# Output projection regrouped: weight units of two full-width row chunks, and attention partial sums held in four PSUM banks

A Trainium2 kernel in raw Bass, reviewed for correctness before it was run.

## The reference

~~~python
import jax, jax.numpy as jnp
from jax import lax
import numpy as np
D_MODEL = 1024
BATCH = 1
SEQ = 512
DEPTH = 2
ATT_WIDTH = D_MODEL // 2
ATT_HEADS = 8
HEAD_DIM = ATT_WIDTH // ATT_HEADS
Q_BLOCK = 128
GMLP_WIDTH = D_MODEL // 4
GMLP_GROUPS = 4
GMLP_GROUP_DIM = GMLP_WIDTH // GMLP_GROUPS
CHUNK = 128
CONV_WIDTH = D_MODEL // 4
CONV_GROUPS = 4
CONV_K = 3
MIX_WIDTH = ATT_WIDTH + GMLP_WIDTH + CONV_WIDTH
SPLIT_SIZES = (ATT_WIDTH, ATT_WIDTH, ATT_WIDTH, ATT_HEADS,
               GMLP_WIDTH, GMLP_WIDTH,
               CONV_WIDTH, CONV_WIDTH, CONV_WIDTH)
IN_COLS = sum(SPLIT_SIZES)
PEER_HEADS = 8
N_KEYS = 128
N_EXPERTS = N_KEYS * N_KEYS
PEER_TOPK = 16
D_KEY = 256
D_HALF = D_KEY // 2
PEER_CHUNK = 128
EPS = 1e-6
kernel_name = "hybrid_fox_gmlp_conv_peer"
def rmsnorm(x, g):
    x32 = x.astype(jnp.float32)
    y = x32 * lax.rsqrt(jnp.mean(x32 * x32, axis=-1, keepdims=True) + EPS)
    return (y * g.astype(jnp.float32)).astype(x.dtype)
def forgetting_attention(q, k, v, cum_logf):
    Bn, S, H, dh = q.shape
    nq = S // Q_BLOCK
    scale = dh ** -0.5
    kh = k.transpose(0, 2, 1, 3)
    vh = v.transpose(0, 2, 1, 3)
    Fk = cum_logf.transpose(0, 2, 1)
    qb = q.reshape(Bn, nq, Q_BLOCK, H, dh).transpose(1, 0, 3, 2, 4)
    Fq = Fk.reshape(Bn, H, nq, Q_BLOCK).transpose(2, 0, 1, 3)
    key_pos = jnp.arange(S)
    def block(args):
        q_blk, fq_blk, i = args
        q_pos = i * Q_BLOCK + jnp.arange(Q_BLOCK)
        logits = jnp.einsum('bhqd,bhkd->bhqk', q_blk, kh).astype(jnp.float32) * scale
        logits = logits + fq_blk[..., :, None] - Fk[..., None, :]
        mask = key_pos[None, :] <= q_pos[:, None]
        logits = jnp.where(mask, logits, -1e30)
        p = jax.nn.softmax(logits, axis=-1).astype(vh.dtype)
        return jnp.einsum('bhqk,bhkd->bhqd', p, vh)
    out = lax.map(block, (qb, Fq, jnp.arange(nq)))
    return out.transpose(1, 0, 3, 2, 4).reshape(Bn, S, H * dh)
def chunked_gmlp(zu, zv, sgu_g, w_spatial, b_spatial):
    Bn, S, _ = zu.shape
    u = jax.nn.gelu(zu)
    v = jax.nn.gelu(zv).reshape(Bn, S, GMLP_GROUPS, GMLP_GROUP_DIM)
    v = rmsnorm(v, sgu_g.reshape(GMLP_GROUPS, GMLP_GROUP_DIM))
    v = v.reshape(Bn, S // CHUNK, CHUNK, GMLP_GROUPS, GMLP_GROUP_DIM)
    tril = jnp.tril(jnp.ones((CHUNK, CHUNK), dtype=bool))
    w = jnp.where(tril[None], w_spatial, jnp.zeros_like(w_spatial))
    mixed = jnp.einsum('gts,bcsgd->bctgd', w, v) + b_spatial.T[:, :, None]
    return u * mixed.reshape(Bn, S, GMLP_WIDTH)
def causal_shift(x, n):
    return jnp.pad(x, ((0, 0), (n, 0), (0, 0)))[:, :x.shape[1], :]
def short_gated_conv(h_in, gate_b, gate_c, conv_w):
    z = gate_c * h_in
    y = conv_w[0] * causal_shift(z, 2) + conv_w[1] * causal_shift(z, 1) + conv_w[2] * z
    return gate_b * y
def peer_ffn(h, w_query, sub_keys, expert_u, expert_v):
    Bn, S, D = h.shape
    T = Bn * S
    ht = h.reshape(T, D)
    q = (ht @ w_query).reshape(T, PEER_HEADS, D_KEY)
    s1 = jnp.einsum('thd,kd->thk', q[..., :D_HALF], sub_keys[0]).astype(jnp.float32)
    s2 = jnp.einsum('thd,kd->thk', q[..., D_HALF:], sub_keys[1]).astype(jnp.float32)
    v1, i1 = lax.top_k(s1, PEER_TOPK)
    v2, i2 = lax.top_k(s2, PEER_TOPK)
    cand = (v1[..., :, None] + v2[..., None, :]).reshape(T, PEER_HEADS, PEER_TOPK * PEER_TOPK)
    sc, ci = lax.top_k(cand, PEER_TOPK)
    e_idx = (jnp.take_along_axis(i1, ci // PEER_TOPK, axis=-1) * N_KEYS
             + jnp.take_along_axis(i2, ci % PEER_TOPK, axis=-1))
    gate = jax.nn.softmax(sc, axis=-1).astype(h.dtype)
    nc = T // PEER_CHUNK
    def chunk(args):
        xc, ec, gc = args
        a = jnp.einsum('chkd,cd->chk', expert_u[ec], xc)
        w = jax.nn.gelu(a) * gc
        return jnp.einsum('chk,chkd->cd', w, expert_v[ec])
    out = lax.map(chunk, (ht.reshape(nc, PEER_CHUNK, D),
                          e_idx.reshape(nc, PEER_CHUNK, PEER_HEADS, PEER_TOPK),
                          gate.reshape(nc, PEER_CHUNK, PEER_HEADS, PEER_TOPK)))
    return out.reshape(Bn, S, D)
def setup_inputs(seed: int = 0) -> dict:
    key = jax.random.key(seed)
    ks = jax.random.split(key, 16)
    f32 = jnp.float32
    nrm = lambda k, shp: jax.random.normal(k, shp, dtype=f32)
    return {
        "x": nrm(ks[0], (BATCH, SEQ, D_MODEL)),
        "norm1_g": 1.0 + 0.05 * nrm(ks[1], (DEPTH, D_MODEL)),
        "w_in": nrm(ks[2], (DEPTH, D_MODEL, IN_COLS)) * D_MODEL ** -0.5,
        "b_forget": 3.0 + 0.5 * nrm(ks[3], (DEPTH, ATT_HEADS)),
        "sgu_norm_g": 1.0 + 0.05 * nrm(ks[4], (DEPTH, GMLP_WIDTH)),
        "w_spatial": nrm(ks[5], (DEPTH, GMLP_GROUPS, CHUNK, CHUNK)) * CHUNK ** -0.5,
        "b_spatial": 1.0 + 0.1 * nrm(ks[6], (DEPTH, GMLP_GROUPS, CHUNK)),
        "conv_w": nrm(ks[7], (DEPTH, CONV_K, CONV_WIDTH)) * CONV_K ** -0.5,
        "mix_norm_g": 1.0 + 0.05 * nrm(ks[8], (DEPTH, MIX_WIDTH)),
        "w_out": nrm(ks[9], (DEPTH, MIX_WIDTH, D_MODEL)) * MIX_WIDTH ** -0.5,
        "norm2_g": 1.0 + 0.05 * nrm(ks[10], (DEPTH, D_MODEL)),
        "w_query": nrm(ks[11], (DEPTH, D_MODEL, PEER_HEADS * D_KEY)) * D_MODEL ** -0.5,
        "sub_keys": nrm(ks[12], (DEPTH, 2, N_KEYS, D_HALF)) * D_HALF ** -0.5,
        "expert_u": nrm(ks[13], (DEPTH, N_EXPERTS, D_MODEL)) * D_MODEL ** -0.5,
        "expert_v": nrm(ks[14], (DEPTH, N_EXPERTS, D_MODEL)) * PEER_HEADS ** -0.5,
        "final_g": 1.0 + 0.05 * nrm(ks[15], (D_MODEL,)),
    }
def reference(x, norm1_g, w_in, b_forget, sgu_norm_g, w_spatial, b_spatial, conv_w,
              mix_norm_g, w_out, norm2_g, w_query, sub_keys, expert_u, expert_v, final_g):
    Bn, S, _ = x.shape
    split_at = [int(s) for s in np.cumsum(SPLIT_SIZES)[:-1]]
    for l in range(DEPTH):
        h = rmsnorm(x, norm1_g[l])
        z = h @ w_in[l]
        zq, zk, zv, zf, gu, gv, c_in, c_b, c_c = jnp.split(z, split_at, axis=-1)
        logf = jax.nn.log_sigmoid((zf + b_forget[l]).astype(jnp.float32))
        cum_logf = jnp.cumsum(logf, axis=1)
        shp = (Bn, S, ATT_HEADS, HEAD_DIM)
        o_att = forgetting_attention(zq.reshape(shp), zk.reshape(shp), zv.reshape(shp), cum_logf)
        o_gmlp = chunked_gmlp(gu, gv, sgu_norm_g[l], w_spatial[l], b_spatial[l])
        o_conv = short_gated_conv(c_in, c_b, c_c, conv_w[l])
        g = mix_norm_g[l]
        mixed = jnp.concatenate([
            rmsnorm(o_att, g[:ATT_WIDTH]),
            rmsnorm(o_gmlp, g[ATT_WIDTH:ATT_WIDTH + GMLP_WIDTH]),
            rmsnorm(o_conv, g[ATT_WIDTH + GMLP_WIDTH:]),
        ], axis=-1)
        x = x + mixed @ w_out[l]
        h2 = rmsnorm(x, norm2_g[l])
        x = x + peer_ffn(h2, w_query[l], sub_keys[l], expert_u[l], expert_v[l])
    return rmsnorm(x, final_g)
_drawn_inputs = setup_inputs
def setup_inputs(seed=0):
    import zlib
    import numpy as np
    out = dict(_drawn_inputs(seed))
    spreads = {}
    factors = {}
    for name, (base, spread) in spreads.items():
        noise = np.random.default_rng([zlib.crc32(name.encode()), seed]).standard_normal(out[name].shape)
        drawn = base * np.exp(spread * noise) if base else spread * noise
        out[name] = __import__('jax').numpy.asarray(drawn.astype(out[name].dtype))
    for name, factor in factors.items():
        out[name] = (out[name] * factor).astype(out[name].dtype)
    return out
~~~

## The kernel before

This version passed the check below.

Parts that the change does not touch are left out, as marked.

~~~python
from contextlib import ExitStack
from itertools import accumulate
import concourse.bass as bass
from concourse import mybir
ALU = mybir.AluOpType
ACT = mybir.ActivationFunctionType
AX = mybir.AxisListType
F32 = mybir.dt.float32
BF16 = mybir.dt.bfloat16
U32 = mybir.dt.uint32
P = 128
HALF = P // 2
EPS = 1e-6
NEG = -3.0e38
MASKED = -1e30
COLS = 256
PAIR = 512
NBUF = 9
UNITBUF = 3
RING = 4
GROUP = 1
BODY = 9
ACT_LAG, DVE_LAG, POOL_LAG = 5, 5, 10
ADD_AT = 1
NORM_STEPS = 12
GAP = 10
LEAST = 400
UNIT_LOAD = 1500
P_STEP, PV_STEP, OUT_STEP, AT_STEP, ATT_TAIL = 2, 4, 5, 6, 7
def trunk_kernel(nc, x_d, norm1_g, w_in, b_forget, sgu_g, w_spatial, b_spatial, conv_w, mix_g, w_out,
                 norm2_g, w_query, sub_keys, uv, final_g, out_d):
    L = norm1_g.shape[0]
    T, D = x_d.shape
    TILES = T // P
    DC = D // P
    H = b_forget.shape[1]
    AW = D // 2
    DH = AW // H
    GW = sgu_g.shape[1]
    GG = w_spatial.shape[2]
    GD = GW // GG
    CW = conv_w.shape[3] * P
    CC = CW // P
    AC = AW // P
    GC = GW // P
    KEYS = sub_keys.shape[3]
    NE = uv.shape[0] // L
    PH = w_query.shape[3] // 2 // P
    UNITS = 2 * PH
    K = 16
    SLOTS = PH * K
    HC = 2
    CHUNKS = PH // HC
    CS = HC * K
    SCALE = float(DH) ** -0.5
    O_Q, O_K, O_V = 0, AW, 2 * AW
    O_F = 3 * AW
    O_G = O_F + H
    O_C = O_G + 2 * GW
    runs = [[0], [1], list(range(2, TILES))], [list(range(a, a + 2)) for a in range(0, TILES, 2)]
    passes = [(l, tiles) for l in range(L) for tiles in runs[min(l, 1)]]
    NP = len(passes)
    MT = max(len(tiles) for _, tiles in passes)
    first_seq = [sum(len(tiles) for _, tiles in passes[:p]) for p in range(NP + 1)]
    tile_of = [t for _, tiles in passes for t in tiles]
    pass_of = [p for p, (_, tiles) in enumerate(passes) for t in tiles]
    def opens_layer(p):
        return p == 0 or passes[p - 1][0] != passes[p][0]
    def closes_layer(p):
        return p == NP - 1 or passes[p + 1][0] != passes[p][0]
    IN = (("G", 0), ("G", 1), ("CC", 0), ("CI", 0), ("CB", 0), ("V", 0), ("V", 1),
          ("Q", 0), ("Q", 1), ("K", 0), ("K", 1))
    N_OUT = D // COLS
    NQ = UNITS * P // COLS
    units = [("G", 0, 0), ("G", 0, 1), ("CC", 0, None), ("CI", 0, None), ("CB", 0, None)]
    units += [(name, 0, half) for name in "VQK" for half in range(2)]
    units += [("O", f, half) for half in (1, 0) for f in range(0, N_OUT, 2)]
    units += [("QY", c, half) for c in range(0, NQ, 2) for half in range(2)]
    NU = len(units)
    HALVES = len([u for u in units if u[0] != "O" and u[2] == 0])
    def token_major(name):
        return name in ("G", "V")
    def together(name, f, nt):
        return [(name, i) for i in range(nt)] if token_major(name) else [(name, f), (name, f + 1)]
    def turns_in(nt):
        order = []
        for name, f in IN:
            if name in ("CC", "CI", "CB"):
                order.append((name, f))
            elif f == 0:
                order += together(name, f, nt)
        return order
    OUT_PARTS = {"OC": (2, AC + GC, DC), "OG": (1, AC, AC + GC), "OA": (0, 0, AC)}
    out_order = [(name, f) for f in range(N_OUT) for name in ("OC", "OG")] + [("OA", f) for f in range(N_OUT)]
    def turns(p):
        nt = len(passes[p][1])
        order = [("T1", i, f) for i in range(nt) for f in range(2)] + [("ZF",)] + turns_in(nt) + [("GM",), ("CS",), ("GT",)]
        for s in range(nt * H + ATT_TAIL):
            order += [("S", s)] if s < nt * H else []
            order += [("P", s - P_STEP)] if P_STEP <= s < nt * H + P_STEP else []
            order += [("AT", s // H - 1)] if s >= H and s % H == AT_STEP else []
        order += out_order
        order += [("T2", i, f) for i in range(nt) for f in range(2)]
        return order + [("QY", c) for c in range(NQ)]
    place, at = {}, 0
    for p in range(NP):
        for key in turns(p):
            place[p, key] = at
            at += 1
    def turn(p, *key):
        return place[p, key]
    def unit_steps(nt):
        return 5 if nt > 1 else 3
    def out_steps(nt, name):
        return nt + 1 if name == "OA" else 1
    def tail_steps(nt):
        return 2 * unit_steps(nt) + 2
    def scores_at(p):
        return 2 * unit_steps(len(passes[p][1])) - 2 if p else 1
    def take_at(p):
        return 2 * unit_steps(len(passes[p][1])) - 2 if p else 2
    def steps_to_queries(p):
        nt = len(passes[p][1])
        return (2 * NORM_STEPS + 4 * nt + nt + len(IN) * unit_steps(nt) + 4 + 3 * (nt * H + ATT_TAIL)
                + N_OUT * sum(out_steps(nt, name) for name in OUT_PARTS))
    def step_weights(p):
        nt, tiles = len(passes[p][1]), passes[p][1]
        unit = [(2 * nt * DC * P - UNIT_LOAD) // unit_steps(nt)] * unit_steps(nt)
        w = [LEAST] * NORM_STEPS + [4 * P] * (2 * nt) + [LEAST] * GAP + [DC * P] * nt
        for _ in IN:
            w += unit
        w += [nt * GW, LEAST, LEAST, nt * GW]
        for s in range(nt * H + ATT_TAIL):
            keys = [(tiles[v // H] + 1) * P if 0 <= v < nt * H else 0 for v in (s, s - P_STEP, s - PV_STEP)]
            w += [2 * keys[0] + P, keys[1], keys[2]]
        for name, f in out_order:
            n = out_steps(nt, name)
            _, lo, hi = OUT_PARTS[name]
            w += [(nt * (hi - lo) * COLS - UNIT_LOAD * (hi - lo) // DC) // n] * n
        w += [LEAST] * NORM_STEPS + [4 * P] * (2 * nt) + [LEAST] * GAP
        for _ in range(NQ):
# ... lines 142 to 145 left out
    def pass_steps(p):
        return len(weights_of[p])
    sums_of = [list(accumulate(w)) for w in weights_of]
    def slots_of(p):
        return len(passes[p][1]) * SLOTS
    def first_slot(p):
        return first_seq[p] * SLOTS
    NSLOTS = first_slot(NP)
    def pace(p):
        if p <= 2 and len(passes[1][1]) == 1:
            split = (first_slot(2) - 20) * sums_of[1][-1] // (sums_of[1][-1] + sums_of[2][-1])
            return (0, split) if p == 1 else (split, first_slot(2) - 20)
        return first_slot(p - 1), first_slot(p) - 20
    def steps_done(n):
        total = pass_steps(0)
        for p in range(1, NP):
            a, b = pace(p)
            total += sum(v * (b - a) <= sums_of[p][-1] * min(max(n + 1 - a, 0), b - a) for v in sums_of[p])
        return total + max(n + 1 - first_slot(NP - 1), 0)
    def due(n):
        return steps_done(n) if n >= 0 else pass_steps(0)
    def route_at(r):
        seq = r // CHUNKS
        if seq in first_seq and r % CHUNKS == 0:
            return CS * r - 18, 2
        p = pass_of[seq]
# ... lines 172 to 181 left out
    with ctx:
        def sb(name, shape, dt=F32):
            return ctx.enter_context(nc.sbuf_tensor(name, shape, dt))
        def sem(name):
            return ctx.enter_context(nc.semaphore(name))
        banks = [ctx.enter_context(nc.psum_tensor(f"bank{n}", [P, 512], F32)) for n in range(RING)]
        heads = [ctx.enter_context(nc.psum_tensor(f"heads{n}", [P, 512], F32)) for n in range(2)]
        acc = [ctx.enter_context(nc.psum_tensor(f"acc{n}", [P, 512], F32)) for n in range(2)]
# ... lines 190 to 280 left out
        s_mask = sem("spatial_mask_done")
        s_unit = [sem(f"unit{n}_loaded") for n in range(UNITBUF)]
        s_wf = sem("forget_weights_loaded")
        s_half = sem("first_rows_multiplied")
        s_scored = sem("scores_in_psum")
        s_taken = sem("scores_taken")
# ... lines 287 to 317 left out
        s_out = sem("final_ready")
        s_st = [sem(f"stored{n}") for n in range(MT)]
        def wait_full(eng, p, *key):
            n = turn(p, *key)
            eng.wait_ge(full[n % RING], n // RING + 1)
            return banks[n % RING]
        def wait_free(eng, p, *key):
            n = turn(p, *key)
            if n >= RING:
                eng.wait_ge(free[n % RING], n // RING)
            return banks[n % RING]
        def is_full(ins, p, *key):
            ins.then_inc(full[turn(p, *key) % RING], 1)
        def is_free(ins, p, *key):
            ins.then_inc(free[turn(p, *key) % RING], 1)
        def wait_freed(eng, p, *key):
            n = turn(p, *key)
            eng.wait_ge(free[n % RING], n // RING + 1)
        def unit_no(p, *key):
            return p * NU + units.index(key)
        def wait_unit_used(eng, p, name, f, half):
            if name != "O" and half == 0:
                before = [u for u in units[:units.index((name, f, half))] if u[0] != "O" and u[2] == 0]
                eng.wait_ge(s_half, HALVES * p + len(before) + 1)
                return
            if name == "O":
                key = ("OA" if half == 0 else "OG", f + 1)
            else:
                key = (name, f) if half is None else together(name, f, len(passes[p][1]))[-1]
            n = turn(p, *key)
            eng.wait_ge(full[n % RING], n // RING + 1)
        def wait_unit(eng, p, *key):
            n = unit_no(p, *key)
            eng.wait_ge(s_unit[n % UNITBUF], 16 * (n // UNITBUF + 1))
            if key[2] is None:
                return wring[n % UNITBUF][:].rearrange("p (c n) -> p c n", c=DC)
            return wring[n % UNITBUF][:].rearrange("p (c n) -> p c n", c=DC // 2)
        squares_before = [4 * first_seq[p] for p in range(NP + 1)]
        def idle(n):
            for _ in range(n):
                yield 1
        def part(done, total, steps):
            return done * steps // total > (done - 1) * steps // total
        def all_steps(dense, last_norms):
            for p in range(NP):
                yield from dense(p)
            yield from last_norms(NP - 1)
        def advance(work, n, count):
            for _ in range(n):
                if next(work, None) is None:
                    return
                count[0] += 1
        block = ctx.enter_context(nc.Block())
        @block.sync
        def _(sp):
            def load_unit(p, name, f, half):
                l, n = passes[p][0], unit_no(p, name, f, half)
                if n >= UNITBUF:
                    wait_unit_used(sp, (n - UNITBUF) // NU, *units[(n - UNITBUF) % NU])
                if name == "O":
                    w, o = w_out, 0
                elif name == "QY":
                    w, o = w_query, 0
                else:
                    w, o = w_in, {"G": O_G, "CC": O_C + 2 * CW, "CI": O_C, "CB": O_C + CW, "V": O_V, "Q": O_Q, "K": O_K}[name]
                width = COLS if half is None else PAIR
                rows = slice(0, DC) if half is None else slice(half * DC // 2, (half + 1) * DC // 2)
                sp.dma_start(wring[n % UNITBUF][:].rearrange("p (c n) -> p c n", n=width),
                             w[l, :, rows, o + f * COLS:o + f * COLS + width]).then_inc(s_unit[n % UNITBUF], 16)
            def load_forget(p):
                if p:
                    m = turn(p - 1, "ZF")
                    sp.wait_ge(full[m % RING], m // RING + 1)
                sp.dma_start(wf[:], w_in[passes[p][0], :, :, O_F:O_F + H]).then_inc(s_wf, 16)
            def load_layer(p):
                l = passes[p][0]
                if p:
                    m = turn(p - 1, "GM")
                    sp.wait_ge(full[m % RING], m // RING + 1)
                    sp.wait_ge(s_scored, NQ * p)
                    sp.wait_ge(s_vn, p)
                sp.dma_start(wsp[:], w_spatial[l]).then_inc(s_layer, 16)
                sp.dma_start(sgu_b[:], sgu_g[l:l + 1, :].broadcast_to([P, GW])).then_inc(s_layer, 16)
                sp.dma_start(keysT[:], sub_keys[l]).then_inc(s_layer, 16)
            def load_gain(p):
                if p:
                    sp.wait_ge(s_h, first_seq[p])
                l = passes[p][0]
                sp.dma_start(gain[:], norm2_g[l:l + 1, :].broadcast_to([P, D])).then_inc(s_gain, 16)
            def load_x(t):
                sp.dma_start(x[:, t, :], x_d[t * P:(t + 1) * P, :]).then_inc(s_xin[t], 16)
            for t in passes[0][1]:
                load_x(t)
            sp.dma_start(g1[:], norm1_g.rearrange("l (c p) -> p l c", p=P), allow_slow_non_contiguous=True).then_inc(s_const, 16)
            for p in range(NP):
                load_forget(p)
                for k, key in enumerate(units):
                    load_unit(p, *key)
                    if p == 0 and k == 0:
                        sp.dma_start(bf[:], b_forget.rearrange("l h -> h l"), allow_slow_non_contiguous=True).then_inc(s_const, 16)
                        sp.dma_start(mixg[:], mix_g.rearrange("l p c -> p l c")).then_inc(s_const, 16)
                        sp.dma_start(bsp[:], b_spatial.rearrange("l p g -> p l g")).then_inc(s_const, 16)
                        sp.dma_start(cw[:], conv_w.rearrange("l p a c -> p l a c")).then_inc(s_const, 16)
                    if k == UNITBUF - 1 and opens_layer(p):
                        load_layer(p)
                    if key == ("K", 0, 1) and opens_layer(p):
                        load_gain(p)
                    if p == 0 and key == ("O", 0, 1):
                        for t in range(TILES):
                            if t not in passes[0][1]:
# ... lines 428 to 433 left out
            for t in range(MT):
                sp.wait_ge(s_st[t], 16 * len(range(t, TILES, MT)))
        @block.gpsimd
        def _(pool):
# ... lines 438 to 441 left out
            nc.gpsimd.iota(iota[:], pattern=[[1, K]], base=0, channel_multiplier=0,
                           allow_small_or_imprecise_dtypes=True).then_inc(s_setup, 1)
            pool.wait_ge(s_setup, 5)
            nc.gpsimd.affine_select(out=ident[:], in_=ident[:], compare_op=ALU.not_equal, fill=1.0, base=0,
# ... lines 446 to 450 left out
            for j in range(2):
                own = slice(j * HALF, (j + 1) * HALF)
                pool.wait_ge(s_setup, 8 + j)
                nc.gpsimd.tensor_copy(identc[own, :], ident[own, own]).then_inc(s_setup, 1)
# ... lines 455 to 511 left out
        def _(act):
            steps = [0]
            def step(ins):
                steps[0] += 1
                ins.then_inc(s_act, 1)
                act.wait_ge(s_act, steps[0])
            def bank_view(b, shape):
                n = 1
# ... lines 520 to 526 left out
            squared = [0]
            def square(src, out, total):
                if squared[0]:
                    act.wait_ge(s_sq, squared[0])
                squared[0] += 1
                nc.scalar.activation(out[:, 0:src.shape[1]], src, ACT.Square, accum_out=total).then_inc(s_sq, 1)
            def gate_exp(seq, c):
                act.wait_ge(s_gexp, chunk_no(seq, c) + 1)
                nc.scalar.activation(top, top, ACT.Exp).then_inc(s_sc, 1)
            roots = [0]
            def dense(p):
                l, tiles = passes[p]
                nt, t0, q0 = len(tiles), tiles[0], first_seq[p]
                N = nt * P
# ... lines 541 to 582 left out
                for s in range(nt * H + ATT_TAIL):
                    if s < nt * H:
                        i, h = s // H, s % H
                        W = (tiles[i] + 1) * P
# ... lines 587 to 680 left out
        def _(dve):
            V = nc.vector
            steps = [0]
            def step(ins):
                steps[0] += 1
                ins.then_inc(s_vec, 1)
                dve.wait_ge(s_vec, steps[0])
            roots = [0]
            def mean_square(dst, src, width):
                return V.tensor_scalar(dst, src, 1.0 / width, EPS, ALU.mult, ALU.add)
            def ask_roots(ins):
# ... lines 692 to 710 left out
            def topk_head(seq, h, k):
# ... lines 712 to 732 left out
                step(V.max_index(n[:, 8:16], v[:, 8:16], s))
            def expert_numbers(l, seq, c, lo, hi):
                n, k = hi - lo, slice(lo * K, hi * K)
                places, sel, self = tidx[:, lo:hi, :].rearrange("p h k -> p (h k)"), tsel[:, k], tself[:, k]
# ... lines 737 to 758 left out
                step(V.tensor_scalar(epart[:, 0, k], epart[:, 0, k], float(l * NE), None, ALU.add))
                V.tensor_copy(eidx[:, seq % 2, c * CS + lo * K:c * CS + hi * K], epart[:, 0, k]).then_inc(s_idx, n)
                dve.wait_ge(s_idx, HC * chunk_no(seq, c) + hi)
            def dense(p):
                l, tiles = passes[p]
                nt, t0, q0 = len(tiles), tiles[0], first_seq[p]
                N = nt * P
                done = squares_before[p]
                yield from idle(3)
                dve.wait_ge(s_sq, done + nt)
                ask_roots(mean_square(r1[:, 0:nt], ss[:, 0:nt], D))
                yield from idle(NORM_STEPS - 3)
# ... lines 771 to 787 left out
                F = Frow[:, t0 * P:t0 * P + N]
                last = unit_steps(nt) - 1
                for name, f in IN:
                    for e in range(unit_steps(nt)):
# ... lines 792 to 829 left out
                        if name == "CB" and e < CC:
                            y = y_cv[:, e, 0:N]
                            wait_freed(dve, p, "CI", 0)
                            step(V.tensor_scalar(y, zpad[:, e, 0:N], cw[:, l, 0, e:e + 1], None, ALU.mult))
                            step(V.scalar_tensor_tensor(out=y, in0=zpad[:, e, 1:N + 1], scalar=cw[:, l, 1, e:e + 1], in1=y,
                                                        op0=ALU.mult, op1=ALU.add))
                            step(V.scalar_tensor_tensor(out=y, in0=zpad[:, e, 2:N + 2], scalar=cw[:, l, 2, e:e + 1], in1=y,
                                                        op0=ALU.mult, op1=ALU.add))
                            if e == 1 and not closes_layer(p):
                                step(V.tensor_copy(carry[:], zpad[:, :, N:N + 2]))
                        if (name, e) == ("CB", last):
# ... lines 841 to 844 left out
                            wait_freed(dve, p, "CB", 0)
                            V.tensor_tensor(mixC[:, :, 0:N], y, mixg[:, l, AC + GC:DC].unsqueeze(2).broadcast_to([P, CC, N]),
                                            ALU.mult).then_inc(s_cv, 1)
                        yield 1
                b = wait_full(dve, p, "GM")
                for g in range(GG):
                    sl = slice(g * GD, (g + 1) * GD)
                    u = ug[:, 0:nt, sl]
                    ins = V.scalar_tensor_tensor(out=u, in0=b[:, 0:nt * GW].rearrange("p (i n) -> p i n", i=nt)[:, :, sl],
# ... lines 854 to 861 left out
                b = wait_full(dve, p, "GT")
                is_free(V.tensor_tensor(hT[:, AC:AC + GC, 0:N], b[:, 0:GC * N].rearrange("p (c n) -> p c n", c=GC),
                                        mixg[:, l, AC:AC + GC].unsqueeze(2).broadcast_to([P, GC, N]), ALU.mult), p, "GT")
                yield 1
                for s in range(nt * H + ATT_TAIL):
                    if s < nt * H:
                        W, d = (tiles[s // H] + 1) * P, s % 2
                        b = wait_full(dve, p, "S", s)
                        if s >= 2:
                            wait_freed(dve, p, "S", s - 2)
                        V.tensor_reduce(nmax[:, d:d + 1], b[:, 0:W], AX.X, ALU.max, negate=True).then_inc(s_nmax, 1)
                    if s >= H and s % H == OUT_STEP:
                        i = s // H - 1
                        if i == 0:
                            dve.wait_ge(s_sq, done + 2 * nt)
                        wait_freed(dve, p, "S", i * H + H - 1)
                        step(V.reciprocal(rinv[:, i * H:(i + 1) * H], rsum[:, i * H:(i + 1) * H]))
                        dve.wait_ge(s_pv, (q0 + i + 1) * H)
                        V.tensor_tensor(o_att[:, i, :].rearrange("p (h d) -> p h d", h=H),
                                        heads[(q0 + i) % 2][:].rearrange("p (h d) -> p h d", h=H),
                                        rinv[:, i * H:(i + 1) * H].unsqueeze(2).broadcast_to([P, H, DH]), ALU.mult)\
                         .then_inc(s_oh, 1)
                    if s == nt * H + ATT_TAIL - 1:
                        dve.wait_ge(s_sq, done + 3 * nt)
                        wait_freed(dve, p, "CS")
                        step(V.memset(rm, 1.0))
                        step(mean_square(rm[:, 0:nt], ssm[:, 0:nt], AW))
                        step(mean_square(rm[:, 2:2 + nt], ssm[:, 2:2 + nt], GW))
                        ask_roots(mean_square(rm[:, 4:4 + nt], ssm[:, 4:4 + nt], CW))
                    yield from (1, 1)
                    if s >= H and s % H == AT_STEP:
                        i = s // H - 1
                        b = wait_full(dve, p, "AT", i)
                        is_free(V.tensor_tensor(hT[:, 0:AC, i * P:(i + 1) * P], b[:].rearrange("p (c n) -> p c n", c=AC),
                                                mixg[:, l, 0:AC].unsqueeze(2).broadcast_to([P, AC, P]), ALU.mult),
                                p, "AT", i)
                    yield 1
                dve.wait_ge(s_rms, roots[0])
                for name, f in out_order:
                    cols, k = slice(f * COLS, (f + 1) * COLS), OUT_PARTS[name][0]
                    yield from idle(out_steps(nt, name) - 1)
                    b = wait_full(dve, p, name, f)
                    if name != "OC":
                        wait_freed(dve, p, "OC" if name == "OG" else "OG", f)
                    for i, t in enumerate(tiles):
                        xs = x[:, t, cols]
                        ins = V.scalar_tensor_tensor(out=xs, in0=b[:, i * COLS:(i + 1) * COLS],
                                                     scalar=rm[:, 2 * k + i:2 * k + i + 1], in1=xs,
                                                     op0=ALU.mult, op1=ALU.add)
                    is_free(ins, p, name, f)
                    if (name, f) == out_order[-1]:
                        wait_freed(dve, p, name, f)
                        dve.nop().then_inc(s_x, nt)
                    yield 1
                yield from idle(3)
                dve.wait_ge(s_sq, done + 4 * nt)
                ask_roots(mean_square(r2[:, 0:nt], ss2[:, 0:nt], D))
                yield from idle(3)
                dve.wait_ge(s_rms, roots[0])
                dve.wait_ge(s_gain, 16 * (l + 1))
                for i, t in enumerate(tiles):
                    V.scalar_tensor_tensor(out=h_nat[:, (q0 + i) % 3, :], in0=x[:, t, :], scalar=r2[:, i:i + 1],
# ... lines 924 to 931 left out
            def add_experts(seq, t):
                dve.wait_ge(s_used, (seq + 1) * SLOTS)
                low, high = slice(0, HALF), slice(HALF, P)
                first, second = slice(0, D // 2), slice(D // 2, D)
                V.tensor_tensor(x[low, t, first], acc[0][low, :], x[low, t, first], ALU.add)
                V.tensor_tensor(x[high, t, second], acc[1][low, :], x[high, t, second], ALU.add)
# ... lines 938 to 959 left out
            for n in range(NSLOTS):
                seq, j = n // SLOTS, n % SLOTS
                for r in routes(n):
                    if n == route_at(r)[0]:
                        plan[r] = routing(passes[0][0] + r // CHUNKS // TILES, r // CHUNKS, r % CHUNKS)
                    for _ in range(route_at(r)[1]):
                        next(plan[r], None)
                advance(work, due(n - DVE_LAG) - count[0], count)
                dve.wait_ge(s_land[n % NBUF], 16 * (n // NBUF + 1))
# ... lines 969 to 980 left out
        def _(pe):
            def mm(out, lhsT, rhs, start, stop):
                return nc.tensor.matmul(out, lhsT, rhs, start=start, stop=stop)
            def dense(p):
                l, tiles = passes[p]
                nt, t0, q0 = len(tiles), tiles[0], first_seq[p]
                N = nt * P
                UN = nt * H
# ... lines 989 to 1010 left out
                def product(name):
                    w = wait_unit(pe, p, name, 0, None)
                    b = wait_free(pe, p, name, 0)
                    done, total = 0, 2 * DC
# ... lines 1015 to 1022 left out
                def pair(name, f):
                    keys = together(name, f, nt)
                    bs = [wait_free(pe, p, *key) for key in keys]
                    groups = 1 if token_major(name) else 2
                    order = [(half, k) for half in range(2) for k in range(len(keys))]
# ... lines 1028 to 1031 left out
                    for half, k in order:
                        w, b = wait_unit(pe, p, name, f, half), bs[k]
                        for j in range(groups):
                            for c in range(half * DC // 2, (half + 1) * DC // 2):
# ... lines 1036 to 1045 left out
                                elif (half, k, j, c) == (0, len(keys) - 1, groups - 1, DC // 2 - 1):
                                    ins.then_inc(s_half, 1)
                                if part(done, total, 2 * unit_steps(nt)):
                                    yield done
# ... lines 1050 to 1057 left out
                for i in range(nt):
                    for g in range(GG):
                        ins = mm(b[:, i * GW + g * GD:i * GW + (g + 1) * GD], wsp[:, g, :], vn[:, i, g * GD:(g + 1) * GD],
                                 True, True)
                is_full(ins, p, "GM")
                yield 1
                pe.wait_ge(s_cvsq, p + 1)
                b = wait_free(pe, p, "CS")
                for i in range(nt):
                    for c in range(CC):
                        ins = mm(b[:, i:i + 1], c_c[:, c, i * P:(i + 1) * P], ones[:, 0:1], c == 0, c == CC - 1)
                is_full(ins, p, "CS")
                yield 1
                yield 1
                pe.wait_ge(s_og, p + 1)
                b = wait_free(pe, p, "GT")
                for c in range(GC):
                    for i in range(nt):
                        ins = nc.tensor.transpose(b[:, c * N + i * P:c * N + (i + 1) * P], ug[:, i, c * P:(c + 1) * P],
                                                  ident[:])
                is_full(ins, p, "GT")
                yield 1
                for name in "VQK":
# ... lines 1081 to 1083 left out
                for s in range(UN + ATT_TAIL):
                    if s < UN:
                        i, h = s // H, s % H
                        W = (tiles[i] + 1) * P
                        r = slice((h % 2) * DH, (h % 2) * DH + DH)
                        b = wait_free(pe, p, "S", s)
                        mm(b[:, 0:W], qT[r, h // 2, i * P:(i + 1) * P], kT[r, h // 2, 0:W], True, False)
                        mm(b[:, 0:W], ident[0:H, h:h + 1].broadcast_to([H, P]), Frow[:, 0:W], False, False)
                        is_full(mm(b[:, W - P:W], ident16[:], causal[:], False, True), p, "S", s)
                    yield 1
                    if P_STEP <= s < UN + P_STEP:
# ... lines 1095 to 1097 left out
                        for c in range(tiles[v // H] + 1):
                            ins = nc.tensor.transpose(b[:, c * P:(c + 1) * P], prob[:, v % 2, c * P:(c + 1) * P], ident[:])
                        is_full(ins, p, "P", v)
                    yield 1
                    if PV_STEP <= s < UN + PV_STEP:
                        w = s - PV_STEP
                        i, h = w // H, w % H
                        wait_freed(pe, p, "P", w)
                        if h == 0 and q0 + i >= 2:
                            pe.wait_ge(s_oh, q0 + i - 1)
                        nk = tiles[i] + 1
                        for c in range(nk):
                            ins = mm(heads[(q0 + i) % 2][:, h * DH:(h + 1) * DH], probT[:, w % 2, c * P:(c + 1) * P],
                                     v_nat[:, c, h * DH:(h + 1) * DH], c == 0, c == nk - 1)
                        ins.then_inc(s_pv, 1)
                    if s >= H and s % H == AT_STEP:
                        i = s // H - 1
                        pe.wait_ge(s_oh, q0 + i + 1)
                        b = wait_free(pe, p, "AT", i)
                        for c in range(AC):
                            ins = nc.tensor.transpose(b[:, c * P:(c + 1) * P], o_att[:, i, c * P:(c + 1) * P], ident[:])
                        is_full(ins, p, "AT", i)
                    yield 1
                wait_freed(pe, p, "GT")
                pe.wait_ge(s_cv, p + 1)
                for name, f in out_order:
                    _, lo, hi = OUT_PARTS[name]
                    w = wait_unit(pe, p, "O", f // 2 * 2, 0 if name == "OA" else 1)
                    if (name, f) == ("OA", 0):
                        for i in range(nt):
                            wait_freed(pe, p, "AT", i)
                    b = wait_free(pe, p, name, f)
                    done, total = 0, (hi - lo) * nt
                    for i in range(nt):
                        for c in range(lo, hi):
                            src = mixC[:, c - AC - GC, i * P:(i + 1) * P] if name == "OC" else hT[:, c, i * P:(i + 1) * P]
                            ins = mm(b[:, i * COLS:(i + 1) * COLS], src, w[:, c % AC, f % 2 * COLS:(f % 2 + 1) * COLS],
                                     c == lo, c == hi - 1)
                            done += 1
                            if done == total:
                                is_full(ins, p, name, f)
                            if part(done, total, out_steps(nt, name)):
                                yield 1
                yield from idle(NORM_STEPS)
                for i in range(nt):
                    pe.wait_ge(s_h, q0 + i + 1)
                    for f in range(2):
                        b = wait_free(pe, p, "T2", i, f)
                        for c in range(4):
                            col = (f * 4 + c) * P
                            ins = nc.tensor.transpose(b[:, c * P:(c + 1) * P], h_nat[:, (q0 + i) % 3, col:col + P], ident[:])
                        is_full(ins, p, "T2", i, f)
                        yield 1
                yield from idle(GAP)
                for i in range(nt):
                    for f in range(2):
                        wait_freed(pe, p, "T2", i, f)
                def unit_scores(c):
                    wait_freed(pe, p, "QY", c)
                    if c >= 2:
                        pe.wait_ge(s_taken, NQ * p + c - 1)
                    b = heads[c % 2]
                    for i in range(nt):
                        for u in range(2):
                            ins = mm(b[:, (2 * i + u) * KEYS:(2 * i + u + 1) * KEYS],
                                     qy[:, c % 2, u * N + i * P:u * N + (i + 1) * P], keysT[:, u, :], True, True)
                    ins.then_inc(s_scored, 1)
                if opens_layer(p):
                    pe.wait_ge(s_layer, 16 * 3 * (l + 1))
                for c in range(0, NQ, 2):
                    e = 0
                    for _ in pair("QY", c):
                        e += 1
                        if p == 0 and c == 0 and e == unit_steps(nt) + 1:
                            unit_scores(0)
                        elif c and e - scores_at(p) in (0, 1) and (p, c - 2 + e - scores_at(p)) != (0, 0):
                            unit_scores(c - 2 + e - scores_at(p))
                        yield 1
# ... lines 1176 to 1184 left out
            for n in range(NSLOTS):
                advance(work, due(n) - count[0], count)
                seq, j = n // SLOTS, n % SLOTS
                if j == 0 and seq:
                    pe.wait_ge(s_xe, seq)
                pe.wait_ge(s_dg, n + 1)
                for rows in range(2):
                    for f in range(2):
                        own = slice(rows * HALF, (rows + 1) * HALF)
                        cols = rows if f == 0 else 1 - rows
                        ins = nc.tensor.matmul(acc[rows][cols * HALF:(cols + 1) * HALF, :], diag[own, n % NBUF, :],
                                               arena[own, n % NBUF, D + f * 512:D + (f + 1) * 512],
                                               start=j == 0, stop=j == SLOTS - 1, skip_group_check=True)
                ins.then_inc(s_used, 1)
            advance(work, 10 ** 6, count)
            assert count[0] == sum(pass_steps(p) for p in range(NP)), count
def kernel(x, norm1_g, w_in, b_forget, sgu_norm_g, w_spatial, b_spatial, conv_w, mix_norm_g, w_out,
# ... lines 1202 to 1208 left out
    L, D = norm1_g.shape
# ... lines 1210 to 1228 left out
    for name, a in arrays.items():
        a = np.ascontiguousarray(a)
        fed[f"in_{name}"] = a
        args.append(nc.dram_tensor(f"in_{name}", a.shape, mybir.dt.from_np(a.dtype), kind="ExternalInput").ap())
    out = nc.dram_tensor("out_0", arrays["x"].shape, F32, kind="ExternalOutput").ap()
# ... lines 1234 to 1237 left out
~~~

## The change

The output-projection weights are now streamed as four units, each holding two of the eight row chunks at full width D, in place of four half-height units 512 columns wide. The conv part uses unit 3, the gMLP part unit 2 and the attention part units 0 and 1. Each unit can therefore be consumed as soon as its own source activations exist. The attention product keeps four PSUM banks open across its two units, and the wait for releasing the first of them joins the existing `s_half` count. The vector engine's step schedule is adjusted to the new completion times.

~~~diff
--- before.py
+++ after.py
@@ -71,14 +71,16 @@
     IN = (("G", 0), ("G", 1), ("CC", 0), ("CI", 0), ("CB", 0), ("V", 0), ("V", 1),
           ("Q", 0), ("Q", 1), ("K", 0), ("K", 1))
     N_OUT = D // COLS
     NQ = UNITS * P // COLS
+    def shares_banks(name, f, half):
+        return f == 0 if name == "O" else half == 0
     units = [("G", 0, 0), ("G", 0, 1), ("CC", 0, None), ("CI", 0, None), ("CB", 0, None)]
     units += [(name, 0, half) for name in "VQK" for half in range(2)]
-    units += [("O", f, half) for half in (1, 0) for f in range(0, N_OUT, 2)]
+    units += [("O", k, None) for k in (3, 2, 0, 1)]
     units += [("QY", c, half) for c in range(0, NQ, 2) for half in range(2)]
     NU = len(units)
-    HALVES = len([u for u in units if u[0] != "O" and u[2] == 0])
+    HALVES = len([u for u in units if shares_banks(*u)])
     def token_major(name):
         return name in ("G", "V")
     def together(name, f, nt):
         return [(name, i) for i in range(nt)] if token_major(name) else [(name, f), (name, f + 1)]
@@ -90,9 +92,9 @@
             elif f == 0:
                 order += together(name, f, nt)
         return order
     OUT_PARTS = {"OC": (2, AC + GC, DC), "OG": (1, AC, AC + GC), "OA": (0, 0, AC)}
-    out_order = [(name, f) for f in range(N_OUT) for name in ("OC", "OG")] + [("OA", f) for f in range(N_OUT)]
+    out_order = [(name, f) for name in ("OC", "OG", "OA") for f in range(N_OUT)]
     def turns(p):
         nt = len(passes[p][1])
         order = [("T1", i, f) for i in range(nt) for f in range(2)] + [("ZF",)] + turns_in(nt) + [("GM",), ("CS",), ("GT",)]
         for s in range(nt * H + ATT_TAIL):
@@ -112,8 +114,11 @@
     def unit_steps(nt):
         return 5 if nt > 1 else 3
     def out_steps(nt, name):
         return nt + 1 if name == "OA" else 1
+    def att_ends(nt):
+        steps = N_OUT * out_steps(nt, "OA")
+        return [-(-steps * (N_OUT + f + 1) // (2 * N_OUT)) - 1 for f in range(N_OUT)]
     def tail_steps(nt):
         return 2 * unit_steps(nt) + 2
     def scores_at(p):
         return 2 * unit_steps(len(passes[p][1])) - 2 if p else 1
@@ -335,21 +340,23 @@
             eng.wait_ge(free[n % RING], n // RING + 1)
         def unit_no(p, *key):
             return p * NU + units.index(key)
         def wait_unit_used(eng, p, name, f, half):
-            if name != "O" and half == 0:
-                before = [u for u in units[:units.index((name, f, half))] if u[0] != "O" and u[2] == 0]
+            if shares_banks(name, f, half):
+                before = [u for u in units[:units.index((name, f, half))] if shares_banks(*u)]
                 eng.wait_ge(s_half, HALVES * p + len(before) + 1)
                 return
             if name == "O":
-                key = ("OA" if half == 0 else "OG", f + 1)
+                key = ({3: "OC", 2: "OG", 1: "OA"}[f], N_OUT - 1)
             else:
                 key = (name, f) if half is None else together(name, f, len(passes[p][1]))[-1]
             n = turn(p, *key)
             eng.wait_ge(full[n % RING], n // RING + 1)
         def wait_unit(eng, p, *key):
             n = unit_no(p, *key)
             eng.wait_ge(s_unit[n % UNITBUF], 16 * (n // UNITBUF + 1))
+            if key[0] == "O":
+                return wring[n % UNITBUF][:].rearrange("p (c n) -> p c n", c=2)
             if key[2] is None:
                 return wring[n % UNITBUF][:].rearrange("p (c n) -> p c n", c=DC)
             return wring[n % UNITBUF][:].rearrange("p (c n) -> p c n", c=DC // 2)
         squares_before = [4 * first_seq[p] for p in range(NP + 1)]
@@ -379,10 +386,12 @@
                 elif name == "QY":
                     w, o = w_query, 0
                 else:
                     w, o = w_in, {"G": O_G, "CC": O_C + 2 * CW, "CI": O_C, "CB": O_C + CW, "V": O_V, "Q": O_Q, "K": O_K}[name]
-                width = COLS if half is None else PAIR
+                width = D if name == "O" else COLS if half is None else PAIR
                 rows = slice(0, DC) if half is None else slice(half * DC // 2, (half + 1) * DC // 2)
+                if name == "O":
+                    rows, f = slice(2 * f, 2 * f + 2), 0
                 sp.dma_start(wring[n % UNITBUF][:].rearrange("p (c n) -> p c n", n=width),
                              w[l, :, rows, o + f * COLS:o + f * COLS + width]).then_inc(s_unit[n % UNITBUF], 16)
             def load_forget(p):
                 if p:
@@ -898,9 +907,10 @@
                     yield 1
                 dve.wait_ge(s_rms, roots[0])
                 for name, f in out_order:
                     cols, k = slice(f * COLS, (f + 1) * COLS), OUT_PARTS[name][0]
-                    yield from idle(out_steps(nt, name) - 1)
+                    if name == "OA":
+                        yield from idle(att_ends(nt)[f] - (att_ends(nt)[f - 1] + 1 if f else 0))
                     b = wait_full(dve, p, name, f)
                     if name != "OC":
                         wait_freed(dve, p, "OC" if name == "OG" else "OG", f)
                     for i, t in enumerate(tiles):
@@ -1119,26 +1129,38 @@
                         is_full(ins, p, "AT", i)
                     yield 1
                 wait_freed(pe, p, "GT")
                 pe.wait_ge(s_cv, p + 1)
-                for name, f in out_order:
-                    _, lo, hi = OUT_PARTS[name]
-                    w = wait_unit(pe, p, "O", f // 2 * 2, 0 if name == "OA" else 1)
-                    if (name, f) == ("OA", 0):
+                for name, k in (("OC", 3), ("OG", 2)):
+                    w = wait_unit(pe, p, "O", k, None)
+                    for f in range(N_OUT):
+                        b = wait_free(pe, p, name, f)
                         for i in range(nt):
-                            wait_freed(pe, p, "AT", i)
-                    b = wait_free(pe, p, name, f)
-                    done, total = 0, (hi - lo) * nt
-                    for i in range(nt):
-                        for c in range(lo, hi):
-                            src = mixC[:, c - AC - GC, i * P:(i + 1) * P] if name == "OC" else hT[:, c, i * P:(i + 1) * P]
-                            ins = mm(b[:, i * COLS:(i + 1) * COLS], src, w[:, c % AC, f % 2 * COLS:(f % 2 + 1) * COLS],
-                                     c == lo, c == hi - 1)
-                            done += 1
-                            if done == total:
-                                is_full(ins, p, name, f)
-                            if part(done, total, out_steps(nt, name)):
-                                yield 1
+                            for c in range(2):
+                                src = mixC[:, c, i * P:(i + 1) * P] if name == "OC" else hT[:, AC + c, i * P:(i + 1) * P]
+                                ins = mm(b[:, i * COLS:(i + 1) * COLS], src, w[:, c, f * COLS:(f + 1) * COLS], c == 0, c == 1)
+                        is_full(ins, p, name, f)
+                        yield 1
+                for i in range(nt):
+                    wait_freed(pe, p, "AT", i)
+                done, total, bs = 0, N_OUT * nt * AC, {}
+                for half in range(2):
+                    w = wait_unit(pe, p, "O", half, None)
+                    for f in range(N_OUT):
+                        if half == 0:
+                            bs[f] = wait_free(pe, p, "OA", f)
+                        for i in range(nt):
+                            for c in range(2):
+                                ins = nc.tensor.matmul(bs[f][:, i * COLS:(i + 1) * COLS], hT[:, 2 * half + c, i * P:(i + 1) * P],
+                                                       w[:, c, f * COLS:(f + 1) * COLS], start=(half, i, c) == (0, 0, 0),
+                                                       stop=(half, i, c) == (1, nt - 1, 1), skip_group_check=True)
+                                done += 1
+                                if (half, i, c) == (1, nt - 1, 1):
+                                    is_full(ins, p, "OA", f)
+                                elif (half, f, i, c) == (0, N_OUT - 1, nt - 1, 1):
+                                    ins.then_inc(s_half, 1)
+                                if part(done, total, N_OUT * out_steps(nt, "OA")):
+                                    yield 1
                 yield from idle(NORM_STEPS)
                 for i in range(nt):
                     pe.wait_ge(s_h, q0 + i + 1)
                     for f in range(2):
~~~

## The check

The check is the build for the chip, then a run in the instruction-level simulator with its race detector on. The run must end, and the outputs must be finite and agree with the reference within bounds. The ways it can end:

A. it passes
B. a data race: two accesses to the same memory (SBUF, PSUM or DRAM) that nothing orders, a PSUM bank conflict among them
C. a semaphore race: a wait that different increments can meet, or an increment or clear that is not ordered with a wait and can change what the wait sees
D. deadlock or hang: instructions wait on each other for ever, whether the build finds the cycle, the simulator stops, or the run times out
E. NaN or inf turns up in an output or on the way
F. wrong values: finite, but they differ from the reference by more than the check allows
G. a read of memory that was never written or still holds another tile's data, or an access out of bounds
H. the build refuses the kernel: no space, an operand or instruction that the hardware rules do not allow, or a check of the builder such as low-precision accumulation
I. the chip stops the program with an error

## The review, before the run

**Shape and layout of the new units.** `w_out[l, :, 2f:2f+2, 0:1024]` is [128, 2, 1024]. The ring buffer viewed with n=1024 is also c=2, and `wait_unit` returns the same c=2 view. The chunk map is right: unit 3 is chunks 6–7 (OC), unit 2 is 4–5 (OG), and units 0 and 1 are 0–3 (OA). `f = 0` is set only after `n` and the reuse wait are computed, so the column offset is right. Safe.

**Reuse of the weight ring (UNITBUF = 3).** NU stays 23, with O3, O2, O0, O1 at indices 11–14.
- The load at index 14 waits for O3 through full ("OC", 3).
- Index 15 waits for O2 through ("OG", 3).
- Index 16 waits for O0 through `s_half`.
- Index 17 waits for O1 through ("OA", 3).

HALVES becomes 9: G, V, Q, K, O0 and four QY. PE increments in that same order, and the O0 increment sits on its last matmul, `(0, N_OUT - 1, nt - 1, 1)`. Safe.

**PSUM banks.** There are four OA turns and RING = 4, so each OA bank is distinct. Each OA turn waits for OG at the same f to be freed, and that wait precedes every write. DVE frees OG without needing OA, so there is no cycle.

The two column regions of a bank (nt = 2) share one start at (0, 0, 0). The Trainium skill's PSUM page says a starting matmul clears the written bits of the whole bank. Region i=1 therefore overwrites first and then accumulates. The second half never starts again, so no partial sum is lost. Safe.

**DVE order on x.** OG waits for the freed OC at the same f, and OA waits for the freed OG. The `ins` that carries the free is the last tile's. Safe.

**Step counts.**
- For nt=1, PE yields 8 OA steps, and `att_ends` is 4, 5, 6, 7.
- For nt=2, PE yields 12, and `att_ends` is 7, 8, 10, 11.
- The first bank is full at matmul 20 of 32 (nt=2), which is in step 7.

PE's totals match `N_OUT * out_steps`, so the final count assertion, which counts PE's steps, can hold; DVE spends the same totals.

**Other users of the old unit keys.** This place deserves the least trust. The sync engine's unit loop still contains `if p == 0 and key == ("O", 0, 1):`, followed by the loop over tiles with `if t not in passes[0][1]`. No hunk touches it.

The key came from the old list `("O", f, half)`. The new list has only ("O", 3, None), ("O", 2, None), ("O", 0, None) and ("O", 1, None). The comparison is now never true.

That branch is where the x tiles outside the first pass are loaded. `passes[0][1]` is [0], and the only other visible call is `for t in passes[0][1]: load_x(t)`. So `x[:, 1..3, :]` is never fetched, and `s_xin[1..3]`, incremented only inside `load_x`, stays at 0.

Python raises nothing, because a comparison with an absent key is legal, so the build succeeds. The sibling test `key == ("K", 0, 1)` still matches, so only the x loads are lost.

Pass 0 uses tile 0 alone and can finish its dense part. Pass 1 is layer 0, tile 1. Its first norm has to wait for `s_xin[1]` to reach 16; that wait is in an omitted part, but the semaphore exists for it. The wait is never met.

The stalled engine then stops producing for pass 1. The others block on squares, roots and full banks, and sync blocks on unit reuse or on `s_st`. Nothing runs to the end.

If some reader did not wait on `s_xin`, the symptom would instead be an unwritten read or NaN. Per-tile semaphores make that unlikely.

Chances: A 4%, B 2%, C 1%, D 86%, E 2%, F 1%, G 3%, H 1%, I 0%.

Forecast: D.

## The result

The version deadlocked.

~~~text
DeadlockException: Deadlock detected!
simulate(): machine quiescent with 34 timeline(s) still parked — deadlock:
  core 0 I-115: parked on SemWait { wait: SyncWait { sync_type: semaphore, id: 113, ant_name: Some("first_rows_multiplied"), wait_mode: sem_ge_imm, wait_value: Some(10), wait_reg: None }, receive_overhead_ns: 0 }
  core 0 I-13927: parked on SemWait { wait: SyncWait { sync_type: semaphore, id: 126, ant_name: Some("square_summed"), wait_mode: sem_ge_imm, wait_value: Some(5), wait_reg: None }, receive_overhead_ns: 7 }
  core 0 I-13929: parked on DeviceAcquire { device: Engine { engine: DVE, component: WAIT_STAGE }, role: OTHER, parts: DeviceParts { mask: 65535, mode: 0 } }
  core 0 I-13930: parked on DeviceAcquire { device: Engine { engine: DVE, component: WAIT_STAGE }, role: OTHER, parts: DeviceParts { mask: 65535, mode: 0 } }
  core 0 I-13932: parked on DeviceAcquire { device: Engine { engine: DVE, component: WAIT_STAGE }, role: OTHER, parts: DeviceParts { mask: 65535, mode: 0 } }
  core 0 I-13934: parked on DeviceAcquire { device: Engine { engine: DVE, component: WAIT_STAGE }, role: OTHER, parts: DeviceParts { mask: 65535, mode: 0 } }
  core 0 I-13936: parked on DeviceAcquire { device: Engine { engine: DVE, component: WAIT_STAGE }, role: OTHER, parts: DeviceParts { mask: 65535, mode: 0 } }
  core 0 I-13938: parked on DeviceAcquire { device: Engine { engine: DVE, component: WAIT_STAGE }, role: OTHER, parts: DeviceParts { mask: 65535, mode: 0 } }
  core 0 I-13940: parked on DeviceAcquire { device: Engine { engine: DVE, component: WAIT_STAGE }, role: OTHER, parts: DeviceParts { mask: 65535, mode: 0 } }
  core 0 I-13941: parked on DeviceAcquire { device: Engine { engine: DVE, component: WAIT_STAGE }, role: OTHER, parts: DeviceParts { mask: 65535, mode: 0 } }
  core 0 I-13945: parked on DeviceAcquire { device: Engine { engine: DVE, component: ISSUE_QUEUE }, role: OTHER, parts: DeviceParts { mask: 65535, mode: 0 } }
  core 0 I-20281: parked on DeviceAcquire { device: Engine { engine: PE, component: WAIT_STAGE }, role: OTHER, parts: DeviceParts { mask: 65535, mode: 0 } }
  core 0 I-20281: parked on SemWait { wait: SyncWait { sync_type: semaphore, id: 158, ant_name: Some("diag_ready"), wait_mode: sem_ge_imm, wait_value: Some(6), wait_reg: None }, receive_overhead_ns: 29 }
  core 0 I-20282: parked on DeviceAcquire { device: Engine { engine: PE, component: WAIT_STAGE }, role: OTHER, parts: DeviceParts { mask: 65535, mode: 0 } }
[cut]
~~~

## The repair

A later version passed the same check. Against the failing version:

~~~diff
--- before.py
+++ after.py
@@ -425,19 +425,19 @@
                     if p == 0 and k == 0:
                         sp.dma_start(bf[:], b_forget.rearrange("l h -> h l"), allow_slow_non_contiguous=True).then_inc(s_const, 16)
                         sp.dma_start(mixg[:], mix_g.rearrange("l p c -> p l c")).then_inc(s_const, 16)
                         sp.dma_start(bsp[:], b_spatial.rearrange("l p g -> p l g")).then_inc(s_const, 16)
                         sp.dma_start(cw[:], conv_w.rearrange("l p a c -> p l a c")).then_inc(s_const, 16)
                     if k == UNITBUF - 1 and opens_layer(p):
                         load_layer(p)
                     if key == ("K", 0, 1) and opens_layer(p):
                         load_gain(p)
-                    if p == 0 and key == ("O", 0, 1):
+                    if p == 0 and key == ("O", 3, None):
                         for t in range(TILES):
                             if t not in passes[0][1]:
                                 load_x(t)
             sp.wait_ge(s_h, first_seq[NP])
             sp.dma_start(gain[:], final_g.rearrange("(a d) -> a d", a=1).broadcast_to([P, D])).then_inc(s_gain, 16)
             for t in range(TILES):
                 sp.wait_ge(s_out, t + 1)
                 sp.dma_start(out_d[t * P:(t + 1) * P, :], fin[:, t % MT, :]).then_inc(s_st[t % MT], 16)
             for t in range(MT):
~~~

## Why

**The fault.** The change renamed the output-projection units. The old list held `("O", f, half)` for f in 0, 2 and half in 1, 0, which included `("O", 0, 1)`. The new line is `units += [("O", k, None) for k in (3, 2, 0, 1)]`.

The sync engine's loop over `units` still asked `if p == 0 and key == ("O", 0, 1):`. No element of the new list equals that tuple, so the branch never runs and Python reports nothing. The branch holds the only `load_x(t)` for tiles outside `passes[0][1]`. With `runs` starting at `[[0], [1], ...]` that set is {0}, so tiles 1 and above are never loaded. Their `s_xin[t]` semaphores, raised in `load_x`, are never raised either.

**From there to the message.**
- Pass 0 needs only tile 0. Pass 1 is tile 1 of layer 0.
- The vector engine waits for `square_summed` at 5. `squares_before[1]` is 4 · 1 = 4 and nt is 1, so this is `dve.wait_ge(s_sq, done + nt)` at the head of pass 1. Four squares were made in pass 0. The fifth should be the scalar engine's sum of squares over tile 1.
- The sync engine waits for `first_rows_multiplied` at 10. HALVES is 9, so 9 · 1 + 0 + 1 = 10 is the wait on ("G", 0, 0) of pass 1. It guards unit 23 + 3 = 26, which is ("CI", 0, None) of pass 1.
- The tensor engine waits for `diag_ready` at 6, which is `pe.wait_ge(s_dg, n + 1)` with n = 5. `due` returns `pass_steps(0)` for negative arguments. With DVE_LAG 5 the vector engine therefore takes no pass-1 step before slot 5, and its norm wait comes only after the three steps of `idle(3)`; ACT_LAG is 5 too. A stall that begins at about slot 5 fits this, but the lines that raise `diag_ready` are omitted, so which engine holds it back is not shown.

**Order in the code.** In the sync stream the skipped loads belong at unit 11 of pass 0, and the parked wait comes later, at unit 26. So sync did not park ahead of the loads; it passed their place without issuing them. On the vector engine, pass 1's norm wait comes before any pass-1 work. The tensor engine cannot multiply pass 1's G unit without the normalized tile 1, so sync's wait cannot be met either. The root is a missing producer: the increment of `s_xin[1]` is not in the program. The other waits follow from that.

**The repair.** One line changes, to `key == ("O", 3, None)`. That unit stands at index 11, where `("O", 0, 1)` stood before, so the remaining tiles load at the same point as in the version that passed. This cures the fault, because it restores the missing loads and their increments. The new unit layout, `shares_banks`, the four open attention banks, `att_ends` and the wait values stayed as they were, and the repaired run passed. Apart from the renamed keys that the old comparison no longer matched, none of them caused the deadlock.

**Not settled.** The printed list is cut, so the instruction that waits directly on `s_xin[1]` is not shown. Neither are the scalar engine's lines around the first squares. That the scalar engine is the one parked there is inferred from `square` raising `s_sq` and from the repair.

## On a chip

It would hang on a chip too: no instruction loads tiles 1 and above or raises their semaphores, so the waits that depend on them are never met. This rests on the code; the Trainium skill's page on debugging hangs lists unsatisfiable semaphore waits among the causes of kernel hangs.

## The review in hindsight

The review was right, and the deciding step was to look past the hunks for code that compares against the renamed keys. It quoted `if p == 0 and key == ("O", 0, 1):`, listed the four new tuples and concluded "The comparison is now never true." It then checked that the sibling test `key == ("K", 0, 1)` still matched.

It followed the consequence into pass 1 and predicted that sync would block "on unit reuse or on `s_st`". The run shows unit reuse. It also marked the wait on `s_xin[1]` as lying in omitted lines and kept a small chance for an unwritten read.

The parts it called safe (ring reuse, the count of nine, accumulation in the open banks, the step totals) are borne out as far as the check reaches, since the repaired version passed with all of them unchanged.

## What to carry to other kernels

When a change alters the form of keys in a schedule list, search the whole kernel for comparisons with literal keys, including code that no hunk touches. A test against a key that no longer exists is legal Python, and it silently removes whatever hung on it. For each such branch, list the loads and increments inside it and ask which waits depend on them. A deadlock printed on several engines can come from one producer missing from the program, so trace each wait value back to its pass and look for an increment that is never issued.
